# Two-layer trunk: neighborhood attention, short convolution, gated MLPs, final norm

A Trainium2 kernel in Tile, and a series of changes to it. Each change is traced through the code, then its result is given.

The kernel keeps the residual stream in `hT` and walks one flat list of `items`; each item multiplies a chunk of up to eight weight blocks for one 128-wide output tile. `prep_to` loads weight chunks on the sync queue ahead of use, and ScalarE and VectorE split them into high and low float32r parts. TensorE accumulates into a rotating PSUM tile, and the item that reaches `kb == self.nk` calls the phase's evacuation function. Attention steps and all norm statistics but the final norm's are queued with `after(n, fn)` and are traced at the end of a later item, after that item's `ph.run`. The framework orders conflicting accesses to each tile in code order, so in this kernel a read traced before a write is never fed by it.

## The inputs

The reference program's inputs, by name, type and shape:

~~~text
x: float32 [1, 256, 2048]
mix_norm: float32 [2, 2048]
ffn_norm: float32 [2, 2048]
final_norm: float32 [2048]
na_w_qkv: float32 [1, 2048, 6144]
na_rpb: float32 [1, 16, 15, 31]
na_w_o: float32 [1, 2048, 2048]
sc_w_in: float32 [1, 2048, 6144]
sc_conv_w: float32 [1, 3, 2048]
sc_w_out: float32 [1, 2048, 2048]
gqa_w_qkv: float32 [0, 2048, 3072]
gqa_q_norm: float32 [0, 128]
gqa_k_norm: float32 [0, 128]
gqa_w_o: float32 [0, 2048, 2048]
ffn_w_up: float32 [2, 2048, 11264]
ffn_conv_w: float32 [2, 3, 11264]
ffn_conv_b: float32 [2, 11264]
ffn_w_down: float32 [2, 5632, 2048]
~~~

## The kernel

This version passes the check below.

~~~python
from contextlib import ExitStack
import concourse.bass as bass
import concourse.tile as tile
from concourse import mybir
from concourse._compat import with_exitstack
F32 = mybir.dt.float32
F32R = mybir.dt.float32r
AF = mybir.ActivationFunctionType
ALU = mybir.AluOpType
AX = mybir.AxisListType
PSUM = bass.MemoryType.PSUM
P = 128
D = 2048
S = 256
KT = D // P
NH = 16
GRID_W = 64
DFF = 5632
FT = DFF // P
HALF = FT // 2
EPS = 1e-6
QSCALE = float(128 ** -0.5)
CH = 8
AHEAD = 4
C_NORM = 0
C_SC = C_NORM + 5 * KT
C_CW = C_SC + 3 * KT
C_CB = C_CW + 2 * 3 * 2 * FT
C_MASK = C_CB + 2 * 2 * FT
C_ID = C_MASK + GRID_W
C_END = C_ID + P
QKV = [(0, 0), (0, 1)] + [x for h in range(1, NH) for x in ((h, 0), (h, 1), (h - 1, 2))] + [(NH - 1, 2)]
@with_exitstack
def trunk(ctx, tc, xT, par, bias, wqkv, wo, wsc, wscout, wup, wdown, out):
    nc = tc.nc
    cp = ctx.enter_context(tc.tile_pool(name="const", bufs=1))
    wp = ctx.enter_context(tc.tile_pool(name="wts", bufs=1))
    ap_ = ctx.enter_context(tc.tile_pool(name="acts", bufs=1))
    tp = ctx.enter_context(tc.tile_pool(name="tmp", bufs=2))
    pm = ctx.enter_context(tc.tile_pool(name="pm", bufs=4, space=PSUM))
    pa = ctx.enter_context(tc.tile_pool(name="pa", bufs=1, space=PSUM))
    pt = cp.tile([P, C_END], F32, name="pt")
    hT = cp.tile([P, KT, S], F32, name="hT")
    ones = cp.tile([P, P], F32, name="ones")
    rstd = cp.tile([P, S], F32, name="rstd")
    acc = cp.tile([P, S], F32, name="acc")
    NPAD = 6
    pads = [cp.tile([P, S + 2], F32, name=f"pad{i}") for i in range(NPAD)]
    pad_at = [0]
    def next_pad():
        pad_at[0] += 1
        return pads[pad_at[0] % NPAD]
    nc.vector.memset(ones, 1.0)
    for p_ in pads:
        nc.gpsimd.memset(p_, 0.0)
    nc.scalar.dma_start(out=pt[:, :C_SC], in_=par[:, :C_SC])
    ident = pt[:, C_ID:C_ID + P]
    mask = pt[:, C_MASK:C_MASK + GRID_W]
    def norm_g(n, k):
        return pt[:, C_NORM + n * KT + k:C_NORM + n * KT + k + 1]
    items = []
    chunks = []
    prepped = []
    def prep_to(n):
        while len(prepped) < min(n, len(chunks)):
            src, w = chunks[len(prepped)]
            raw = wp.tile([P, CH * P], F32, name="raw", tag="raw", bufs=5)
            hi = wp.tile([P, CH * P], F32R, name="hi", tag="hi", bufs=6)
            lo = wp.tile([P, CH * P], F32R, name="lo", tag="lo", bufs=6)
            nc.sync.dma_start(out=raw[:, :w], in_=src)
            nc.scalar.copy(out=hi[:, :w], in_=raw[:, :w])
            nc.vector.tensor_sub(out=lo[:, :w], in0=raw[:, :w], in1=hi[:, :w].bitcast(F32))
            prepped.append((hi, lo))
    class Phase:
        def __init__(self, w, fts, nk, src, evac, defer=0, kd=1, intro=0):
            self.w, self.nk, self.src, self.evac = w, nk, src, evac
            self.ps = {}
            late = []
            for k0 in range(0, nk if intro else 0, CH // 2):
                for ft in fts[:intro]:
                    items.append((self, ft, len(chunks), k0, k0, k0 + CH // 2))
                    chunks.append((w[ft, :, k0 * P:(k0 + CH // 2) * P], CH // 2 * P))
            fts = fts[intro:]
            for i, ft in enumerate(fts):
                part = i < defer
                for k0 in range(0, nk, CH):
                    k1 = min(k0 + CH, nk)
                    c = len(chunks)
                    chunks.append((w[ft, :, k0 * P:k1 * P], (k1 - k0) * P))
                    cut = max(min(k1, nk - kd), k0) if part else k1
                    if cut > k0:
                        items.append((self, ft, c, k0, k0, cut))
                    if cut < k1:
                        late.append((self, ft, c, k0, cut, k1))
                if i == defer - 1 or (i == len(fts) - 1 and i < defer):
                    items.extend(late)
                    late = []
        def run(self, ft, c, k0, ka, kb):
            hi, lo = prepped[c]
            if ka == 0:
                self.ps[ft] = pm.tile([P, 2 * S], F32, name="mm", tag="mm")
            ps = self.ps[ft]
            for k in range(ka, kb):
                x = self.src[k]
                o = (k - k0) * P
                nc.tensor.matmul(ps, lhsT=hi[:, o:o + P], rhs=x, start=k == 0, stop=False)
                nc.tensor.matmul(ps[:, S:], lhsT=lo[:, o:o + P], rhs=x[:, :S], start=False,
                                 stop=k == self.nk - 1)
            if kb == self.nk:
                self.evac(ft, self.ps.pop(ft))
    later = []
    def after(n, fn):
        later.append((at[0] + n, fn))
    at = [0]
    def split(dst, src):
        nc.scalar.copy(out=dst[:, :S], in_=src)
        nc.vector.tensor_sub(out=dst[:, S:], in0=src, in1=dst[:, :S].bitcast(F32))
    def scaled_split(dst, src, g):
        nc.scalar.activation(dst[:, :S], src, AF.Copy, scale=g)
        nc.vector.scalar_tensor_tensor(out=dst[:, S:], in0=src, scalar=g, in1=dst[:, :S].bitcast(F32),
                                       op0=ALU.mult, op1=ALU.subtract)
    def act_tile():
        return ap_.tile([P, 2 * S], F32R, name="act", tag="act", bufs=HALF)
    def a_tile():
        return ap_.tile([P, 2 * S], F32R, name="a", tag="a", bufs=KT)
    def normed(dst, ps):
        corr = tp.tile([P, S], F32, name="corr", tag="corr", bufs=3)
        nc.scalar.copy(out=corr, in_=ps[:, S:])
        nc.vector.tensor_add(out=corr, in0=ps[:, :S], in1=corr)
        nc.vector.tensor_mul(out=dst, in0=corr, in1=rstd)
    def conv(x, w, b):
        c = tp.tile([P, S], F32, name="conv", tag="conv", bufs=4)
        if b is None:
            nc.scalar.activation(c, x[:, 1:S + 1], AF.Copy, scale=w[1])
        else:
            nc.scalar.activation(c, x[:, 1:S + 1], AF.Identity, scale=w[1], bias=b)
        for tap in (0, 2):
            nc.vector.scalar_tensor_tensor(out=c, in0=x[:, tap:tap + S], scalar=w[tap], in1=c,
                                           op0=ALU.mult, op1=ALU.add)
        return c
    def stats(sums):
        ps = pa.tile([P, S], F32, name="st", tag="st")
        for i, x in enumerate(sums):
            nc.tensor.matmul(ps, lhsT=ones, rhs=x, start=i == 0, stop=i == len(sums) - 1)
        v = tp.tile([P, S], F32, name="v", tag="v", bufs=1)
        r = tp.tile([P, S], F32, name="r", tag="r", bufs=1)
        t = tp.tile([P, S], F32, name="t", tag="t", bufs=1)
        nc.vector.tensor_scalar(out=v, in0=ps, scalar1=1.0 / D, scalar2=EPS, op0=ALU.mult, op1=ALU.add)
        nc.scalar.activation(r, v, AF.Sqrt)
        nc.vector.reciprocal(out=r, in_=r)
        nc.vector.tensor_mul(out=t, in0=r, in1=r)
        nc.vector.scalar_tensor_tensor(out=t, in0=t, scalar=-0.5, in1=v, op0=ALU.mult, op1=ALU.mult)
        nc.vector.scalar_tensor_tensor(out=rstd, in0=t, scalar=1.5, in1=r, op0=ALU.add, op1=ALU.mult)
    def residual(ps, ft):
        nc.vector.tensor_add(out=hT[:, ft, :], in0=ps[:, S:], in1=hT[:, ft, :])
        nc.vector.tensor_add(out=hT[:, ft, :], in0=ps[:, :S], in1=hT[:, ft, :])
    def squares(ft):
        if ft == 0:
            nc.gpsimd.tensor_mul(out=acc, in0=hT[:, ft, :], in1=hT[:, ft, :])
        else:
            q = tp.tile([P, S], F32, name="q", tag="q")
            nc.gpsimd.tensor_mul(out=q, in0=hT[:, ft, :], in1=hT[:, ft, :])
            nc.gpsimd.tensor_add(out=acc, in0=acc, in1=q)
    def to_norm(n, a):
        def evac(ft, ps):
            residual(ps, ft)
            a[ft] = a_tile()
            scaled_split(a[ft], hT[:, ft, :], norm_g(n, ft))
            squares(ft)
            if ft == KT - 1:
                after(1, lambda: stats([acc]))
        return evac
    a0 = [None] * KT
    a1 = [None] * KT
    a2 = [None] * KT
    a3 = [None] * KT
    oT = [None] * NH
    heads = {}
    def qkv_evac(f, ps):
        h, which = QKV[f]
        t = tp.tile([P, S], F32, name=f"n{which}", tag=f"n{which}")
        normed(t, ps)
        heads.setdefault(h, {})[which] = t
        if which == 0:
            b = tp.tile([P, 6 * GRID_W], F32, name="bias", tag="bias")
            nc.gpsimd.dma_start(out=b, in_=bias[:, h, :])
            nc.gpsimd.tensor_add(out=b.rearrange("p (i c) -> p i c", c=GRID_W),
                                 in0=b.rearrange("p (i c) -> p i c", c=GRID_W),
                                 in1=mask.unsqueeze(1).broadcast_to([P, 6, GRID_W]))
            heads[h]["b"] = b
        if which == 1:
            after(2, lambda: scores(h))
        if which == 2:
            after(2, lambda: values(h))
    def scores(h):
        x = heads[h]
        sc = pa.tile([P, 2, S], F32, name="sc", tag="sc")
        for t in range(2):
            nc.tensor.matmul(sc[:, t, :], lhsT=x[0][:, t * P:(t + 1) * P], rhs=x[1], start=True, stop=True)
        s = tp.tile([P, 2, S], F32, name="s", tag="s")
        m = tp.tile([P, 2], F32, name="m", tag="m")
        z = tp.tile([P, 2], F32, name="z", tag="z")
        for t in range(2):
            nc.vector.scalar_tensor_tensor(out=s[:, t, :], in0=sc[:, t, :], scalar=QSCALE,
                                           in1=x["b"][:, (2 - 2 * t) * GRID_W:(6 - 2 * t) * GRID_W],
                                           op0=ALU.mult, op1=ALU.add)
        nc.vector.tensor_reduce(out=m, in_=s, axis=AX.X, op=ALU.max, negate=True)
        for t in range(2):
            nc.scalar.activation(s[:, t, :], s[:, t, :], AF.Exp, bias=m[:, t:t + 1], accum_out=z[:, t:t + 1])
        nc.vector.reciprocal(out=z, in_=z)
        for t in range(2):
            nc.vector.tensor_scalar_mul(s[:, t, :], s[:, t, :], z[:, t:t + 1])
        x["p"] = s
        after(3, lambda: probs(h))
    def values(h):
        x = heads[h]
        tr = pa.tile([P, 2, S], F32, name="tr", tag="tr")
        for t in range(2):
            nc.tensor.transpose(tr[:, 0, t * P:(t + 1) * P], x[2][:, t * P:(t + 1) * P], ident)
        v = tp.tile([P, 2, P], F32, name="vn", tag="vn")
        nc.scalar.copy(out=v, in_=tr[:, 0, :].rearrange("p (t d) -> p t d", d=P))
        x["v"] = v
        if "pT" in x:
            after(1, lambda: mix(h))
    def probs(h):
        x = heads[h]
        tr = pa.tile([P, 2, S], F32, name="tr", tag="tr")
        for k in range(2):
            for t in range(2):
                nc.tensor.transpose(tr[:, k, t * P:(t + 1) * P], x["p"][:, t, k * P:(k + 1) * P], ident)
        pT = tp.tile([P, 2, S], F32, name="pT", tag="pT")
        nc.scalar.copy(out=pT, in_=tr)
        x["pT"] = pT
        if "v" in x:
            after(2, lambda: mix(h))
    def mix(h):
        x = heads.pop(h)
        o = pa.tile([P, S], F32, name="o", tag="o")
        for k in range(2):
            nc.tensor.matmul(o, lhsT=x["v"][:, k, :], rhs=x["pT"][:, k, :], start=k == 0, stop=k == 1)
        oT[h] = act_tile()
        nc.scalar.copy(out=oT[h][:, :S], in_=o)
        nc.vector.tensor_sub(out=oT[h][:, S:], in0=o, in1=oT[h][:, :S].bitcast(F32))
    yT = [None] * KT
    sc_of = {}
    def sc_evac(f, ps):
        j, which = divmod(f, 3)
        w = [pt[:, C_SC + 3 * j + i:C_SC + 3 * j + i + 1] for i in range(3)]
        t = tp.tile([P, S], F32, name=f"n{which}", tag=f"n{which}")
        normed(t, ps)
        if which == 0:
            sc_of["gc"] = t
        elif which == 1:
            pad = next_pad()
            nc.vector.tensor_mul(out=pad[:, 1:S + 1], in0=sc_of["gc"], in1=t)
            sc_of["c"] = conv(pad, w, None)
        else:
            nc.vector.tensor_mul(out=t, in0=t, in1=sc_of["c"])
            yT[j] = act_tile()
            split(yT[j], t)
    glu = {}
    def up_evac(layer, act):
        def evac(f, ps):
            j, which = divmod(f, 2)
            ft = j + which * FT
            w = [pt[:, C_CW + (layer * 2 * FT + ft) * 3 + i:C_CW + (layer * 2 * FT + ft) * 3 + i + 1] for i in range(3)]
            b = pt[:, C_CB + layer * 2 * FT + ft:C_CB + layer * 2 * FT + ft + 1]
            pad = next_pad()
            normed(pad[:, 1:S + 1], ps)
            c = conv(pad, w, b)
            if which == 0:
                g = tp.tile([P, S], F32, name="g", tag="g")
                nc.scalar.activation(g, c, AF.Silu)
                glu["g"] = g
            else:
                nc.vector.tensor_mul(out=c, in0=c, in1=glu["g"])
                act[j % HALF] = act_tile()
                split(act[j % HALF], c)
        return evac
    def half_evac(ft, ps):
        residual(ps, ft)
    def last_evac(ft, ps):
        residual(ps, ft)
        if ft < KT - 1:
            squares(ft)
            nc.scalar.activation(hT[:, ft, :], hT[:, ft, :], AF.Copy, scale=norm_g(4, ft))
            if ft == 0:
                nc.scalar.activation(tp.tile([P, 1], F32, name="m", tag="m"), ones[:, :1], AF.Sqrt)
            return
        q = tp.tile([P, S], F32, name="q", tag="q")
        nc.scalar.activation(q, hT[:, ft, :], AF.Square)
        nc.vector.tensor_scalar_mul(hT[:, ft, :], hT[:, ft, :], norm_g(4, ft))
        stats([acc, q])
        for i in range(0, KT, 2):
            nc.vector.tensor_mul(out=hT[:, i:i + 2, :], in0=hT[:, i:i + 2, :],
                                 in1=rstd.unsqueeze(1).broadcast_to([P, 2, S]))
            (nc.sync if i % 4 else nc.scalar).dma_start(out=out[:, i:i + 2, :], in_=hT[:, i:i + 2, :])
    def mlp(layer, a, evac):
        for half in range(2):
            act = [None] * HALF
            lo = half * HALF
            Phase(wup[layer], [f for j in range(lo, lo + HALF) for f in (2 * j, 2 * j + 1)], KT, a, up_evac(layer, act))
            Phase(wdown[layer, half], range(KT), HALF, act, evac if half else half_evac, defer=2, kd=1)
    Phase(wqkv, range(3 * NH), KT, a0, qkv_evac, intro=3)
    Phase(wo, range(KT), KT, oT, to_norm(1, a1), defer=2, kd=1)
    mlp(0, a1, to_norm(2, a2))
    Phase(wsc, range(3 * KT), KT, a2, sc_evac)
    Phase(wscout, range(KT), KT, yT, to_norm(3, a3))
    mlp(1, a3, last_evac)
    for k in range(0, KT, 2):
        nc.scalar.dma_start(out=hT[:, k:k + 2, :], in_=xT[:, k:k + 2, :])
    nc.gpsimd.dma_start(out=pt[:, C_SC:], in_=par[:, C_SC:])
    first = []
    for i in range(0, KT, 4):
        sq = wp.tile([P, 4, S], F32, name="sq", tag="raw", bufs=5)
        for k in range(i, i + 4, 2):
            nc.gpsimd.tensor_mul(out=sq[:, k - i:k - i + 2, :], in0=hT[:, k:k + 2, :], in1=hT[:, k:k + 2, :])
            for kk in (k, k + 1):
                a0[kk] = a_tile()
                scaled_split(a0[kk], hT[:, kk, :], norm_g(0, kk))
            prep_to(1 + k // 2)
        first.append(sq)
    def first_stats():
        sums = []
        for sq in first:
            x2 = tp.tile([P, S], F32, name="x2", tag="conv", bufs=4)
            nc.vector.tensor_reduce(out=x2, in_=sq.rearrange("p k t -> p t k"), axis=AX.X, op=ALU.add)
            sums.append(x2)
        stats(sums)
    after(8, first_stats)
    for i, (ph, ft, c, k0, ka, kb) in enumerate(items):
        at[0] = i
        prep_to(c + 1 + AHEAD)
        ph.run(ft, c, k0, ka, kb)
        due = [x for x in later if x[0] <= i]
        later[:] = [x for x in later if x[0] > i]
        for _, fn in due:
            fn()
def _tiles(w, cols):
    import numpy as np
    k, n = w.shape
    t = np.asarray(w).reshape(k // P, P, n // P, P).transpose(2, 1, 0, 3)
    return np.ascontiguousarray(t[cols]).reshape(len(cols), P, k)
def kernel(x, mix_norm, ffn_norm, final_norm, na_w_qkv, na_rpb, na_w_o, sc_w_in, sc_conv_w, sc_w_out,
           gqa_w_qkv, gqa_q_norm, gqa_k_norm, gqa_w_o, ffn_w_up, ffn_conv_w, ffn_conv_b, ffn_w_down):
    import numpy as np
    import concourse.bacc as bacc
    from concourse.bass_utils import run_bass_kernel_spmd
    f32 = np.float32
    per = lambda v: np.asarray(v).reshape(-1, P).T
    norms = [mix_norm[0], ffn_norm[0], mix_norm[1], ffn_norm[1], final_norm]
    q = np.arange(P) % GRID_W
    c = np.arange(GRID_W)
    c0 = np.clip(q - 8, 0, GRID_W - 16)[:, None]
    mask = np.where((c >= c0) & (c < c0 + 16), 0.0, -1e30).astype(f32)
    taps = lambda w: np.asarray(w).reshape(3, -1, P).transpose(2, 1, 0).reshape(P, -1)
    par = np.concatenate(
        [per(v) for v in norms]
        + [taps(sc_conv_w[0])]
        + [taps(ffn_conv_w[i]) for i in range(2)]
        + [per(ffn_conv_b[i]) for i in range(2)]
        + [mask, np.eye(P, dtype=f32)], axis=1)
    assert par.shape == (P, C_END)
    dc = np.clip(c[None, :] - c[:, None] + 15, 0, 30)
    rpb = np.asarray(na_rpb)[0]
    low = rpb[:, 5:11][:, :, dc]
    high = rpb[:, 4:10][:, :, dc]
    bias = np.concatenate([low.transpose(2, 0, 1, 3), high.transpose(2, 0, 1, 3)]).reshape(P, NH, 6 * GRID_W)
    qkv = [w * NH + h for h, w in QKV]
    sc = [w * KT + j for j in range(KT) for w in (1, 2, 0)]
    up = [w * FT + j for j in range(FT) for w in range(2)]
    arrays = {
        "xT": np.asarray(x)[0].T.reshape(KT, P, S).transpose(1, 0, 2),
        "par": par,
        "bias": bias,
        "wqkv": _tiles(na_w_qkv[0], qkv),
        "wo": _tiles(na_w_o[0], list(range(KT))),
        "wsc": _tiles(sc_w_in[0], sc),
        "wscout": _tiles(sc_w_out[0], list(range(KT))),
        "wup": np.stack([_tiles(ffn_w_up[i], up) for i in range(2)]),
        "wdown": np.stack([np.stack([_tiles(np.asarray(ffn_w_down[i])[h * HALF * P:(h + 1) * HALF * P], list(range(KT)))
                                     for h in range(2)]) for i in range(2)]),
    }
    nc = bacc.Bacc("TRN2", target_bir_lowering=False, num_devices=1)
    args = []
    ins = {}
    for name, a in arrays.items():
        a = np.ascontiguousarray(a)
        ins[f"in_{name}"] = a
        args.append(nc.dram_tensor(f"in_{name}", a.shape, mybir.dt.from_np(a.dtype), kind="ExternalInput").ap())
    out = nc.dram_tensor("out", (P, KT, S), F32, kind="ExternalOutput").ap()
    with tile.TileContext(nc) as tc:
        trunk(tc, *args, out)
    r = run_bass_kernel_spmd(nc, [ins], core_ids=[0])
    o = r.results[0]["out"]
    return np.ascontiguousarray(o.transpose(1, 0, 2).reshape(D, S).T).reshape(1, S, D)
~~~

## The check

Each version is built for the chip and then run in the instruction-level simulator with its race detector on. The run must end, and the outputs must be finite and agree with the reference within bounds. A version can fail by a data race (a PSUM bank conflict among them), a semaphore race, a deadlock, NaN or inf, wrong values, a read of memory that it has not written, or a refusal by the build. The simulator fills memory that was never written with NaN and refuses most reads of bytes that still belong to an earlier tile. Tile gives a tile its slot at its first write; tiles of one tag take their slots in the order in which the code first writes them, while other ready work may be reordered; a deadlock over slots is found when the kernel is built.

## Change 1, to the kernel above

~~~diff
--- before.py
+++ after.py
@@ -279,29 +279,24 @@
         return evac
     def half_evac(ft, ps):
         residual(ps, ft)
+    fin = cp.tile([P, KT, S], F32, name="fin") if False else None
     def last_evac(ft, ps):
         residual(ps, ft)
-        if ft < KT - 1:
-            squares(ft)
-            nc.scalar.activation(hT[:, ft, :], hT[:, ft, :], AF.Copy, scale=norm_g(4, ft))
-            if ft == 0:
-                nc.scalar.activation(tp.tile([P, 1], F32, name="m", tag="m"), ones[:, :1], AF.Sqrt)
-            return
-        q = tp.tile([P, S], F32, name="q", tag="q")
-        nc.scalar.activation(q, hT[:, ft, :], AF.Square)
-        nc.vector.tensor_scalar_mul(hT[:, ft, :], hT[:, ft, :], norm_g(4, ft))
-        stats([acc, q])
-        for i in range(0, KT, 2):
-            nc.vector.tensor_mul(out=hT[:, i:i + 2, :], in0=hT[:, i:i + 2, :],
-                                 in1=rstd.unsqueeze(1).broadcast_to([P, 2, S]))
-            (nc.sync if i % 4 else nc.scalar).dma_start(out=out[:, i:i + 2, :], in_=hT[:, i:i + 2, :])
+        squares(ft)
+        nc.scalar.activation(hT[:, ft, :], hT[:, ft, :], AF.Copy, scale=norm_g(4, ft))
+        if ft == KT - 1:
+            stats([acc])
+            for i in range(0, KT, 4):
+                nc.vector.tensor_mul(out=hT[:, i:i + 4, :], in0=hT[:, i:i + 4, :],
+                                     in1=rstd.unsqueeze(1).broadcast_to([P, 4, S]))
+                nc.sync.dma_start(out=out[:, i:i + 4, :], in_=hT[:, i:i + 4, :])
     def mlp(layer, a, evac):
         for half in range(2):
             act = [None] * HALF
             lo = half * HALF
             Phase(wup[layer], [f for j in range(lo, lo + HALF) for f in (2 * j, 2 * j + 1)], KT, a, up_evac(layer, act))
             Phase(wdown[layer, half], range(KT), HALF, act, evac if half else half_evac, defer=2, kd=1)
-    Phase(wqkv, range(3 * NH), KT, a0, qkv_evac, intro=3)
+    Phase(wqkv, range(3 * NH), KT, a0, qkv_evac)
     Phase(wo, range(KT), KT, oT, to_norm(1, a1), defer=2, kd=1)
     mlp(0, a1, to_norm(2, a2))
     Phase(wsc, range(3 * KT), KT, a2, sc_evac)
~~~

The change replaces `last_evac` with one path that scales each tile, calls `stats([acc])` and stores four k-tiles at a time, and it drops `intro=3` from the `wqkv` phase. Two things are to be checked: whether `rstd` is written by `first_stats` before the first `normed` of `qkv_evac` reads it, and whether `acc` holds all `KT` unscaled squares when the final `stats` reads it.

Without `intro`, `Phase.__init__` cuts each `wqkv` tile by `range(0, nk, CH)` with `nk` 16 and `CH` 8. Tile `f` therefore owns items `2f` and `2f + 1`, and `qkv_evac` runs inside item `2f + 1`. The kept line `after(8, first_stats)` is called while `at[0]` is 0. The item loop runs due functions after `ph.run`, so `stats` is traced at the end of item 8. `rstd` has no memset, and `stats` is its only writer.

Item 1 thus traces `nc.vector.tensor_mul(out=dst, in0=corr, in1=rstd)` before any write of `rstd`, and items 3, 5 and 7 do the same. Dependencies follow code order, so the write in item 8 waits for these reads and cannot supply them.

In `last_evac`, `squares(0)` writes `acc`, tiles 1 to 15 add to it, and each `squares(ft)` stands before the in-place `AF.Copy`. The final `stats([acc])` follows `squares(15)`, so `acc` is complete. The version already breaks in item 1, where `normed` reads an unwritten `rstd`.

Verdict: it reads memory that it has not written, or goes out of bounds.

Result: the version read memory that it had not written, or went out of bounds.

~~~text
RuntimeError: Attempt to read data for sbuf tensor rstd_76 (id: 9) accessed memory that's uninitialized
~~~

## Change 2, to the kernel above

~~~diff
--- before.py
+++ after.py
@@ -177,8 +177,8 @@
     oT = [None] * NH
     heads = {}
     def qkv_evac(f, ps):
-        h, which = QKV[f]
-        t = tp.tile([P, S], F32, name=f"n{which}", tag=f"n{which}")
+        h, which = divmod(f, 3)
+        t = tp.tile([P, S], F32, name="qkv"[which] + "T", tag="qkv"[which] + "T")
         normed(t, ps)
         heads.setdefault(h, {})[which] = t
         if which == 0:
@@ -189,9 +189,9 @@
                                  in1=mask.unsqueeze(1).broadcast_to([P, 6, GRID_W]))
             heads[h]["b"] = b
         if which == 1:
-            after(2, lambda: scores(h))
+            after(1, lambda: scores(h))
         if which == 2:
-            after(2, lambda: values(h))
+            after(1, lambda: values(h))
     def scores(h):
         x = heads[h]
         sc = pa.tile([P, 2, S], F32, name="sc", tag="sc")
~~~

The change makes `qkv_evac` take head and role from `divmod(f, 3)`, gives its tiles the tags `qT`, `kT` and `vT`, and runs `scores` and `values` one item sooner. Two things are to be checked: whether `divmod(f, 3)` names the tile that the host's `qkv` list places at `f`, and whether the added tags fit in SBUF beside `n0`, `n1` and `n2`.

The host still builds `qkv = [w * NH + h for h, w in QKV]`, and `QKV` starts (0, 0), (0, 1), (1, 0). At `f` = 2 the host places the query of head 1, while `divmod(2, 3)` names the value of head 0. The names disagree, which would give wrong attention, but only once instructions execute.

Pool `tmp` is sized while building. Its tags per partition are `corr` 3 KiB, `conv` 4, `v`, `r` and `t` 3 together, `q` 2, `bias` 3, `s` 4, `vn` 2, `pT` 4, `g` 2, and `n0` to `n2` 6, plus the small `m` and `z`. That is just over 33 KiB. `sc_evac` still uses `n0` to `n2`, so `qT`, `kT` and `vT` add three tags of two 1 KiB slots, and the total passes 39 KiB.

Pool `const` holds about 28.5 KiB, `wts` 20 + 24 + 24 = 68, and `acts` (22 + 16) × 2 = 76. The Trainium skill's SBUF page gives about 208 KiB usable, so about 35 KiB remain. `tmp` does not fit, and the build stops before any wrong head is computed.

Verdict: the build refuses it.

Result: the version was refused by the build.

~~~text
ValueError: Not enough space for pool "tmp" with 39.125 kb per partition, max_allocated=0 in MemoryType.SB. There was 35.15625 kb per partition left
  Pool allocated at kernel.py:39
  line 393, in kernel: trunk(tc, *args, out)
~~~

## Change 3, to the kernel above

~~~diff
--- before.py
+++ after.py
@@ -279,22 +279,17 @@
         return evac
     def half_evac(ft, ps):
         residual(ps, ft)
+    fin = cp.tile([P, KT, S], F32, name="fin") if False else None
     def last_evac(ft, ps):
         residual(ps, ft)
-        if ft < KT - 1:
-            squares(ft)
-            nc.scalar.activation(hT[:, ft, :], hT[:, ft, :], AF.Copy, scale=norm_g(4, ft))
-            if ft == 0:
-                nc.scalar.activation(tp.tile([P, 1], F32, name="m", tag="m"), ones[:, :1], AF.Sqrt)
-            return
-        q = tp.tile([P, S], F32, name="q", tag="q")
-        nc.scalar.activation(q, hT[:, ft, :], AF.Square)
-        nc.vector.tensor_scalar_mul(hT[:, ft, :], hT[:, ft, :], norm_g(4, ft))
-        stats([acc, q])
-        for i in range(0, KT, 2):
-            nc.vector.tensor_mul(out=hT[:, i:i + 2, :], in0=hT[:, i:i + 2, :],
-                                 in1=rstd.unsqueeze(1).broadcast_to([P, 2, S]))
-            (nc.sync if i % 4 else nc.scalar).dma_start(out=out[:, i:i + 2, :], in_=hT[:, i:i + 2, :])
+        squares(ft)
+        nc.scalar.activation(hT[:, ft, :], hT[:, ft, :], AF.Copy, scale=norm_g(4, ft))
+        if ft == KT - 1:
+            stats([acc])
+            for i in range(0, KT, 4):
+                nc.vector.tensor_mul(out=hT[:, i:i + 4, :], in0=hT[:, i:i + 4, :],
+                                     in1=rstd.unsqueeze(1).broadcast_to([P, 4, S]))
+                nc.sync.dma_start(out=out[:, i:i + 4, :], in_=hT[:, i:i + 4, :])
     def mlp(layer, a, evac):
         for half in range(2):
             act = [None] * HALF
~~~

The change gives `last_evac` one path for all tiles, with the last square also summed into `acc`, and stores the output in groups of four k-tiles on the sync queue. Two things are to be checked: whether `squares` reads each `hT` tile before the in-place scaling overwrites it, and whether `acc` contains every tile's squares when `stats([acc])` reads it.

For each `ft` the code order is `residual(ps, ft)`, `squares(ft)`, then the `AF.Copy` activation that writes `hT[:, ft, :]` in place. `squares` reads that slice in one GpSimd `tensor_mul`, whose output goes to `acc` or to a `q` tile. The activation overwrites bytes that this multiply reads, so the framework makes ScalarE wait for it. Every square is taken from the unscaled residual.

The last `wdown` phase uses `defer=2`, which inserts the late items of tiles 0 and 1 directly after their early ones. Evacuations therefore come in the order 0 to 15. `squares(0)` overwrites the old `acc`, and tiles 1 to 15 each add one `q`. At `ft == KT - 1` the call `stats([acc])` follows the fifteenth addition, and its single matmul has start and stop both true.

The four `tensor_mul` calls then read the new `rstd` and the scaled slices, and each DMA reads a group after its multiply. At the head of the kernel `intro=3` is kept: the first `normed` is in item 9, and `first_stats` ends item 8.

Verdict: it passes the check.

Result: the version passed the check.

## Change 4, to the kernel above

~~~diff
--- before.py
+++ after.py
@@ -29,7 +29,6 @@
 C_MASK = C_CB + 2 * 2 * FT
 C_ID = C_MASK + GRID_W
 C_END = C_ID + P
-QKV = [(0, 0), (0, 1)] + [x for h in range(1, NH) for x in ((h, 0), (h, 1), (h - 1, 2))] + [(NH - 1, 2)]
 @with_exitstack
 def trunk(ctx, tc, xT, par, bias, wqkv, wo, wsc, wscout, wup, wdown, out):
     nc = tc.nc
@@ -53,7 +52,7 @@
     nc.vector.memset(ones, 1.0)
     for p_ in pads:
         nc.gpsimd.memset(p_, 0.0)
-    nc.scalar.dma_start(out=pt[:, :C_SC], in_=par[:, :C_SC])
+    nc.scalar.dma_start(out=pt, in_=par)
     ident = pt[:, C_ID:C_ID + P]
     mask = pt[:, C_MASK:C_MASK + GRID_W]
     def norm_g(n, k):
@@ -72,15 +71,10 @@
             nc.vector.tensor_sub(out=lo[:, :w], in0=raw[:, :w], in1=hi[:, :w].bitcast(F32))
             prepped.append((hi, lo))
     class Phase:
-        def __init__(self, w, fts, nk, src, evac, defer=0, kd=1, intro=0):
+        def __init__(self, w, fts, nk, src, evac, defer=0, kd=1, start=None):
             self.w, self.nk, self.src, self.evac = w, nk, src, evac
             self.ps = {}
             late = []
-            for k0 in range(0, nk if intro else 0, CH // 2):
-                for ft in fts[:intro]:
-                    items.append((self, ft, len(chunks), k0, k0, k0 + CH // 2))
-                    chunks.append((w[ft, :, k0 * P:(k0 + CH // 2) * P], CH // 2 * P))
-            fts = fts[intro:]
             for i, ft in enumerate(fts):
                 part = i < defer
                 for k0 in range(0, nk, CH):
@@ -149,8 +143,9 @@
         nc.scalar.activation(r, v, AF.Sqrt)
         nc.vector.reciprocal(out=r, in_=r)
         nc.vector.tensor_mul(out=t, in0=r, in1=r)
-        nc.vector.scalar_tensor_tensor(out=t, in0=t, scalar=-0.5, in1=v, op0=ALU.mult, op1=ALU.mult)
-        nc.vector.scalar_tensor_tensor(out=rstd, in0=t, scalar=1.5, in1=r, op0=ALU.add, op1=ALU.mult)
+        nc.vector.tensor_mul(out=t, in0=t, in1=v)
+        nc.vector.tensor_scalar(out=t, in0=t, scalar1=-0.5, scalar2=1.5, op0=ALU.mult, op1=ALU.add)
+        nc.vector.tensor_mul(out=rstd, in0=r, in1=t)
     def residual(ps, ft):
         nc.vector.tensor_add(out=hT[:, ft, :], in0=ps[:, S:], in1=hT[:, ft, :])
         nc.vector.tensor_add(out=hT[:, ft, :], in0=ps[:, :S], in1=hT[:, ft, :])
@@ -177,7 +172,7 @@
     oT = [None] * NH
     heads = {}
     def qkv_evac(f, ps):
-        h, which = QKV[f]
+        h, which = divmod(f, 3)
         t = tp.tile([P, S], F32, name=f"n{which}", tag=f"n{which}")
         normed(t, ps)
         heads.setdefault(h, {})[which] = t
@@ -189,9 +184,9 @@
                                  in1=mask.unsqueeze(1).broadcast_to([P, 6, GRID_W]))
             heads[h]["b"] = b
         if which == 1:
-            after(2, lambda: scores(h))
+            after(1, lambda: scores(h))
         if which == 2:
-            after(2, lambda: values(h))
+            after(1, lambda: values(h))
     def scores(h):
         x = heads[h]
         sc = pa.tile([P, 2, S], F32, name="sc", tag="sc")
@@ -211,7 +206,7 @@
         for t in range(2):
             nc.vector.tensor_scalar_mul(s[:, t, :], s[:, t, :], z[:, t:t + 1])
         x["p"] = s
-        after(3, lambda: probs(h))
+        after(2, lambda: probs(h))
     def values(h):
         x = heads[h]
         tr = pa.tile([P, 2, S], F32, name="tr", tag="tr")
@@ -220,8 +215,6 @@
         v = tp.tile([P, 2, P], F32, name="vn", tag="vn")
         nc.scalar.copy(out=v, in_=tr[:, 0, :].rearrange("p (t d) -> p t d", d=P))
         x["v"] = v
-        if "pT" in x:
-            after(1, lambda: mix(h))
     def probs(h):
         x = heads[h]
         tr = pa.tile([P, 2, S], F32, name="tr", tag="tr")
@@ -231,8 +224,7 @@
         pT = tp.tile([P, 2, S], F32, name="pT", tag="pT")
         nc.scalar.copy(out=pT, in_=tr)
         x["pT"] = pT
-        if "v" in x:
-            after(2, lambda: mix(h))
+        after(1, lambda: mix(h))
     def mix(h):
         x = heads.pop(h)
         o = pa.tile([P, S], F32, name="o", tag="o")
@@ -301,33 +293,29 @@
             lo = half * HALF
             Phase(wup[layer], [f for j in range(lo, lo + HALF) for f in (2 * j, 2 * j + 1)], KT, a, up_evac(layer, act))
             Phase(wdown[layer, half], range(KT), HALF, act, evac if half else half_evac, defer=2, kd=1)
-    Phase(wqkv, range(3 * NH), KT, a0, qkv_evac, intro=3)
+    Phase(wqkv, range(3 * NH), KT, a0, qkv_evac)
     Phase(wo, range(KT), KT, oT, to_norm(1, a1), defer=2, kd=1)
     mlp(0, a1, to_norm(2, a2))
     Phase(wsc, range(3 * KT), KT, a2, sc_evac)
     Phase(wscout, range(KT), KT, yT, to_norm(3, a3))
     mlp(1, a3, last_evac)
-    for k in range(0, KT, 2):
-        nc.scalar.dma_start(out=hT[:, k:k + 2, :], in_=xT[:, k:k + 2, :])
-    nc.gpsimd.dma_start(out=pt[:, C_SC:], in_=par[:, C_SC:])
+    for i in range(0, KT, 4):
+        nc.scalar.dma_start(out=hT[:, i:i + 4, :], in_=xT[:, i:i + 4, :])
+        if i == 0:
+            prep_to(1)
+    for i in range(0, KT, 4):
+        for k in range(i, i + 4):
+            a0[k] = a_tile()
+            scaled_split(a0[k], hT[:, k, :], norm_g(0, k))
+        prep_to(1 + i // 4)
     first = []
     for i in range(0, KT, 4):
         sq = wp.tile([P, 4, S], F32, name="sq", tag="raw", bufs=5)
-        for k in range(i, i + 4, 2):
-            nc.gpsimd.tensor_mul(out=sq[:, k - i:k - i + 2, :], in0=hT[:, k:k + 2, :], in1=hT[:, k:k + 2, :])
-            for kk in (k, k + 1):
-                a0[kk] = a_tile()
-                scaled_split(a0[kk], hT[:, kk, :], norm_g(0, kk))
-            prep_to(1 + k // 2)
-        first.append(sq)
-    def first_stats():
-        sums = []
-        for sq in first:
-            x2 = tp.tile([P, S], F32, name="x2", tag="conv", bufs=4)
-            nc.vector.tensor_reduce(out=x2, in_=sq.rearrange("p k t -> p t k"), axis=AX.X, op=ALU.add)
-            sums.append(x2)
-        stats(sums)
-    after(8, first_stats)
+        x2 = tp.tile([P, S], F32, name="x2", tag="conv", bufs=4)
+        nc.scalar.activation(sq, hT[:, i:i + 4, :], AF.Square)
+        nc.vector.tensor_reduce(out=x2, in_=sq.rearrange("p k t -> p t k"), axis=AX.X, op=ALU.add)
+        first.append(x2)
+    after(0, lambda: stats(first))
     for i, (ph, ft, c, k0, ka, kb) in enumerate(items):
         at[0] = i
         prep_to(c + 1 + AHEAD)
@@ -366,7 +354,7 @@
     low = rpb[:, 5:11][:, :, dc]
     high = rpb[:, 4:10][:, :, dc]
     bias = np.concatenate([low.transpose(2, 0, 1, 3), high.transpose(2, 0, 1, 3)]).reshape(P, NH, 6 * GRID_W)
-    qkv = [w * NH + h for h, w in QKV]
+    qkv = [w * NH + h for h in range(NH) for w in range(3)]
     sc = [w * KT + j for j in range(KT) for w in (1, 2, 0)]
     up = [w * FT + j for j in range(FT) for w in range(2)]
     arrays = {
~~~

The change loads `pt` in one DMA, orders the qkv tiles head by head, removes `intro`, reschedules the attention steps, and rewrites the first statistics and the `rstd` arithmetic. Two things are to be checked: whether `x["v"]` and `x["pT"]` both exist whenever the now unguarded `mix` runs, and whether `stats(first)` writes `rstd` before the first `normed` reads it.

Tile `f` evacuates in item `2f + 1`, and both `divmod(f, 3)` and the new host list give `f = 3h + w`. The key of head `h` arrives in item `6h + 3`, so `scores(h)` ends item `6h + 4` and queues `probs(h)` for item `6h + 6`. The value arrives in item `6h + 5` and queues `values(h)` for item `6h + 6` too. Both run at the end of that item, setting `x["pT"]` and `x["v"]`, and `probs` queues `mix(h)` for item `6h + 7`. Both entries exist by then. For head 15 `mix` ends item 97, and `wo` first reads `oT[15]` in its late item 100.

The call `after(0, lambda: stats(first))` is made with `at[0]` at 0, so it is due at the end of item 0. The first `normed` belongs to `f` = 0 in item 1, after `rstd` is written. The four `x2` tiles fill the four `conv` slots, and no other `conv` tile is claimed before `up_evac`. The rewritten arithmetic still yields r · (1.5 − 0.5 · v · r²).

Verdict: it passes the check.

Result: the version passed the check.

## Change 5, on top of change 4

~~~diff
--- before.py
+++ after.py
@@ -132,10 +132,9 @@
             nc.vector.scalar_tensor_tensor(out=c, in0=x[:, tap:tap + S], scalar=w[tap], in1=c,
                                            op0=ALU.mult, op1=ALU.add)
         return c
-    def stats(sums):
+    def stats():
         ps = pa.tile([P, S], F32, name="st", tag="st")
-        for i, x in enumerate(sums):
-            nc.tensor.matmul(ps, lhsT=ones, rhs=x, start=i == 0, stop=i == len(sums) - 1)
+        nc.tensor.matmul(ps, lhsT=ones, rhs=acc, start=True, stop=True)
         v = tp.tile([P, S], F32, name="v", tag="v", bufs=1)
         r = tp.tile([P, S], F32, name="r", tag="r", bufs=1)
         t = tp.tile([P, S], F32, name="t", tag="t", bufs=1)
@@ -163,7 +162,7 @@
             scaled_split(a[ft], hT[:, ft, :], norm_g(n, ft))
             squares(ft)
             if ft == KT - 1:
-                after(1, lambda: stats([acc]))
+                after(2, stats)
         return evac
     a0 = [None] * KT
     a1 = [None] * KT
@@ -271,22 +270,17 @@
         return evac
     def half_evac(ft, ps):
         residual(ps, ft)
+    fin = cp.tile([P, KT, S], F32, name="fin") if False else None
     def last_evac(ft, ps):
         residual(ps, ft)
-        if ft < KT - 1:
-            squares(ft)
-            nc.scalar.activation(hT[:, ft, :], hT[:, ft, :], AF.Copy, scale=norm_g(4, ft))
-            if ft == 0:
-                nc.scalar.activation(tp.tile([P, 1], F32, name="m", tag="m"), ones[:, :1], AF.Sqrt)
-            return
-        q = tp.tile([P, S], F32, name="q", tag="q")
-        nc.scalar.activation(q, hT[:, ft, :], AF.Square)
-        nc.vector.tensor_scalar_mul(hT[:, ft, :], hT[:, ft, :], norm_g(4, ft))
-        stats([acc, q])
-        for i in range(0, KT, 2):
-            nc.vector.tensor_mul(out=hT[:, i:i + 2, :], in0=hT[:, i:i + 2, :],
-                                 in1=rstd.unsqueeze(1).broadcast_to([P, 2, S]))
-            (nc.sync if i % 4 else nc.scalar).dma_start(out=out[:, i:i + 2, :], in_=hT[:, i:i + 2, :])
+        squares(ft)
+        nc.scalar.activation(hT[:, ft, :], hT[:, ft, :], AF.Copy, scale=norm_g(4, ft))
+        if ft == KT - 1:
+            stats()
+            for i in range(0, KT, 4):
+                nc.vector.tensor_mul(out=hT[:, i:i + 4, :], in0=hT[:, i:i + 4, :],
+                                     in1=rstd.unsqueeze(1).broadcast_to([P, 4, S]))
+                nc.sync.dma_start(out=out[:, i:i + 4, :], in_=hT[:, i:i + 4, :])
     def mlp(layer, a, evac):
         for half in range(2):
             act = [None] * HALF
@@ -308,14 +302,9 @@
             a0[k] = a_tile()
             scaled_split(a0[k], hT[:, k, :], norm_g(0, k))
         prep_to(1 + i // 4)
-    first = []
-    for i in range(0, KT, 4):
-        sq = wp.tile([P, 4, S], F32, name="sq", tag="raw", bufs=5)
-        x2 = tp.tile([P, S], F32, name="x2", tag="conv", bufs=4)
-        nc.scalar.activation(sq, hT[:, i:i + 4, :], AF.Square)
-        nc.vector.tensor_reduce(out=x2, in_=sq.rearrange("p k t -> p t k"), axis=AX.X, op=ALU.add)
-        first.append(x2)
-    after(0, lambda: stats(first))
+    for i in range(KT):
+        squares(i)
+    after(4, stats)
     for i, (ph, ft, c, k0, ka, kb) in enumerate(items):
         at[0] = i
         prep_to(c + 1 + AHEAD)
~~~

The change makes `stats` read only `acc`, builds the first sums with `squares`, delays the `stats` calls in the item loop, and gives `last_evac` one path for all tiles. Two things are to be checked: whether `after(4, stats)` writes `rstd` before the first `qkv_evac` reads it, and whether `after(2, stats)` in `to_norm` updates `rstd` before the next phase's first evacuation.

`after(4, stats)` is called while `at[0]` is still 0, so `stats` becomes due at the end of item 4. Each `wqkv` tile takes two items, and `qkv_evac` for `f` = 0 runs inside item 1, for `f` = 1 inside item 3. Both go through `normed`, whose last line multiplies by `in1=rstd`. `rstd` is allocated without a memset and written only by the last line of `stats`. The `squares` loop fills `acc` early, but `acc` alone does not produce `rstd`. The read in item 1 therefore precedes every write, and code order makes the later write wait for it.

In `to_norm`, let the evacuation of tile 15 fall in item `i`. The next phase has `nk` 16, so its first tile occupies items `i + 1` and `i + 2`, and its evacuation runs inside `ph.run` of item `i + 2`. `after(2, stats)` is served only after that `ph.run`. This first evacuation would use the previous norm's `rstd`, a second fault that gives wrong values.

That fault lies after the whole `wqkv` phase. The unwritten `rstd` in item 1 is met first.

Verdict: it reads memory that it has not written, or goes out of bounds.

Result: the version read memory that it had not written, or went out of bounds.

~~~text
RuntimeError: Attempt to read data for sbuf tensor rstd_76 (id: 9) accessed memory that's uninitialized
~~~

## Change 6, on top of change 4

~~~diff
--- before.py
+++ after.py
@@ -315,7 +315,7 @@
         nc.scalar.activation(sq, hT[:, i:i + 4, :], AF.Square)
         nc.vector.tensor_reduce(out=x2, in_=sq.rearrange("p k t -> p t k"), axis=AX.X, op=ALU.add)
         first.append(x2)
-    after(0, lambda: stats(first))
+    after(1, lambda: stats(first))
     for i, (ph, ft, c, k0, ka, kb) in enumerate(items):
         at[0] = i
         prep_to(c + 1 + AHEAD)
~~~

The change moves the first `stats(first)` call from the end of item 0 to the end of item 1. Two things are to be checked: whether the `x2` tiles in `first` keep their `conv` slots until `stats` has read them, and whether `rstd` is written before the first `normed` call in `qkv_evac` reads it.

The list `first` holds four `x2` tiles with `tag="conv", bufs=4`, one for each `i` in 0, 4, 8 and 12. The only other user of that tag is `conv`, called from `up_evac` and `sc_evac`. Those evacuations come after the 96 `wqkv` items and all of `wo`. Waiting one more item leaves every `x2` in its slot until the `stats` matmuls have read it.

`after(1, lambda: stats(first))` is called with `at[0]` at 0, so its entry is due at index 1. The loop body calls `ph.run(ft, c, k0, ka, kb)` first, and collects `due` functions only afterwards. A `wqkv` tile has chunks at `k0` 0 and 8, so item 1 carries `kb` = 16 for `f` = 0. Inside that `ph.run`, `self.evac` reaches `qkv_evac` and then `normed`.

`normed` reads `rstd` in its closing `tensor_mul`. `rstd` has no memset and no writer except `stats`, which is traced later in the same pass of the loop. The read comes first in code order, so it meets memory that nothing has written.

Verdict: it reads memory that it has not written, or goes out of bounds.

Result: the version read memory that it had not written, or went out of bounds.

~~~text
RuntimeError: Attempt to read data for sbuf tensor rstd_76 (id: 9) accessed memory that's uninitialized
~~~

## Change 7, on top of change 4

~~~diff
--- before.py
+++ after.py
@@ -173,7 +173,7 @@
     heads = {}
     def qkv_evac(f, ps):
         h, which = divmod(f, 3)
-        t = tp.tile([P, S], F32, name=f"n{which}", tag=f"n{which}")
+        t = tp.tile([P, S], F32, name="qkv"[which] + "T", tag="qkv"[which] + "T")
         normed(t, ps)
         heads.setdefault(h, {})[which] = t
         if which == 0:
@@ -271,22 +271,17 @@
         return evac
     def half_evac(ft, ps):
         residual(ps, ft)
+    fin = cp.tile([P, KT, S], F32, name="fin") if False else None
     def last_evac(ft, ps):
         residual(ps, ft)
-        if ft < KT - 1:
-            squares(ft)
-            nc.scalar.activation(hT[:, ft, :], hT[:, ft, :], AF.Copy, scale=norm_g(4, ft))
-            if ft == 0:
-                nc.scalar.activation(tp.tile([P, 1], F32, name="m", tag="m"), ones[:, :1], AF.Sqrt)
-            return
-        q = tp.tile([P, S], F32, name="q", tag="q")
-        nc.scalar.activation(q, hT[:, ft, :], AF.Square)
-        nc.vector.tensor_scalar_mul(hT[:, ft, :], hT[:, ft, :], norm_g(4, ft))
-        stats([acc, q])
-        for i in range(0, KT, 2):
-            nc.vector.tensor_mul(out=hT[:, i:i + 2, :], in0=hT[:, i:i + 2, :],
-                                 in1=rstd.unsqueeze(1).broadcast_to([P, 2, S]))
-            (nc.sync if i % 4 else nc.scalar).dma_start(out=out[:, i:i + 2, :], in_=hT[:, i:i + 2, :])
+        squares(ft)
+        nc.scalar.activation(hT[:, ft, :], hT[:, ft, :], AF.Copy, scale=norm_g(4, ft))
+        if ft == KT - 1:
+            stats([acc])
+            for i in range(0, KT, 4):
+                nc.vector.tensor_mul(out=hT[:, i:i + 4, :], in0=hT[:, i:i + 4, :],
+                                     in1=rstd.unsqueeze(1).broadcast_to([P, 4, S]))
+                nc.sync.dma_start(out=out[:, i:i + 4, :], in_=hT[:, i:i + 4, :])
     def mlp(layer, a, evac):
         for half in range(2):
             act = [None] * HALF
~~~

The change gives the `qkv_evac` tiles the tags `qT`, `kT` and `vT`, and gives `last_evac` one path that sums all squares in `acc` and stores four k-tiles at a time. Two things are to be checked: whether all pools still fit in SBUF with these tags beside `n0`, `n1` and `n2`, and whether `acc` holds all unscaled squares when `stats([acc])` reads it.

`sc_evac` still allocates with `tag=f"n{which}"`, so `n0`, `n1` and `n2` keep their slots in `tmp`. `qT`, `kT` and `vT` are three further tags of two `[P, S]` F32 slots, 2 KiB per partition each and 6 KiB together. The other tags are `corr` 3 KiB, `conv` 4, `v`, `r` and `t` 3, `q` 2, `bias` 3, `s` 4, `vn` 2, `pT` 4 and `g` 2. With 6 for `n0` to `n2` and the small `m` and `z`, the pool stood just above 33 KiB and now needs more than 39.

The other SBUF pools take about 28.5 KiB in `const`, 68 in `wts` and 76 in `acts`, about 172.5 in all. The Trainium skill's SBUF page puts usable space at about 208 KiB per partition, which leaves about 35. The pool cannot be placed, and the build refuses it.

In `last_evac`, `squares(ft)` precedes each in-place scaling, `squares(0)` resets `acc`, and `stats([acc])` follows `squares(15)`. That place is in order, but no instruction of it gets to run.

Verdict: the build refuses it.

Result: the version was refused by the build.

~~~text
ValueError: Not enough space for pool "tmp" with 39.125 kb per partition, max_allocated=0 in MemoryType.SB. There was 35.15625 kb per partition left
  Pool allocated at kernel.py:38
  line 376, in kernel: trunk(tc, *args, out)
~~~

## Change 8, on top of change 4

~~~diff
--- before.py
+++ after.py
@@ -271,22 +271,17 @@
         return evac
     def half_evac(ft, ps):
         residual(ps, ft)
+    fin = cp.tile([P, KT, S], F32, name="fin") if False else None
     def last_evac(ft, ps):
         residual(ps, ft)
-        if ft < KT - 1:
-            squares(ft)
-            nc.scalar.activation(hT[:, ft, :], hT[:, ft, :], AF.Copy, scale=norm_g(4, ft))
-            if ft == 0:
-                nc.scalar.activation(tp.tile([P, 1], F32, name="m", tag="m"), ones[:, :1], AF.Sqrt)
-            return
-        q = tp.tile([P, S], F32, name="q", tag="q")
-        nc.scalar.activation(q, hT[:, ft, :], AF.Square)
-        nc.vector.tensor_scalar_mul(hT[:, ft, :], hT[:, ft, :], norm_g(4, ft))
-        stats([acc, q])
-        for i in range(0, KT, 2):
-            nc.vector.tensor_mul(out=hT[:, i:i + 2, :], in0=hT[:, i:i + 2, :],
-                                 in1=rstd.unsqueeze(1).broadcast_to([P, 2, S]))
-            (nc.sync if i % 4 else nc.scalar).dma_start(out=out[:, i:i + 2, :], in_=hT[:, i:i + 2, :])
+        squares(ft)
+        nc.scalar.activation(hT[:, ft, :], hT[:, ft, :], AF.Copy, scale=norm_g(4, ft))
+        if ft == KT - 1:
+            stats([acc])
+            for i in range(0, KT, 4):
+                nc.vector.tensor_mul(out=hT[:, i:i + 4, :], in0=hT[:, i:i + 4, :],
+                                     in1=rstd.unsqueeze(1).broadcast_to([P, 4, S]))
+                nc.sync.dma_start(out=out[:, i:i + 4, :], in_=hT[:, i:i + 4, :])
     def mlp(layer, a, evac):
         for half in range(2):
             act = [None] * HALF
~~~

The change replaces the two branches of `last_evac` with one path that squares and scales every tile, then normalizes and stores `hT` four k-tiles at a time. Two things are to be checked: whether `acc` includes the square of tile `KT - 1` before `stats([acc])` reads it, and whether each `hT` group is scaled by both `norm_g` and the final `rstd` before its DMA reads it.

`last_evac` calls `squares(ft)` unconditionally, and the test `ft == KT - 1` comes after it. For tile 15, GpSimd multiplies `hT[:, 15, :]` into a `q` tile and adds `q` to `acc`, and only then is the `stats([acc])` matmul traced. That matmul reads `acc`, so it waits for the addition. Tiles evacuate from 0 to 15: `squares(0)` overwrites `acc` and fifteen additions follow. Each square reads its slice before the `AF.Copy` activation writes it, and the framework orders that write after the read.

The activation with `scale=norm_g(4, ft)` runs once per tile, so all sixteen slices carry their gain when tile 15 ends. `stats` then writes `rstd`. The loop `range(0, KT, 4)` has four trips, whose slices cover k-tiles 0 to 15 once each. In every trip the `tensor_mul` reads four scaled slices and `rstd`, and the `nc.sync.dma_start` reads the same bytes of `hT` that the multiply has just written. The store therefore waits for both factors.

Verdict: it passes the check.

Result: the version passed the check.

## Change 9, on top of change 8

~~~diff
--- before.py
+++ after.py
@@ -52,7 +52,7 @@
     nc.vector.memset(ones, 1.0)
     for p_ in pads:
         nc.gpsimd.memset(p_, 0.0)
-    nc.scalar.dma_start(out=pt, in_=par)
+    nc.scalar.dma_start(out=pt[:, :C_SC], in_=par[:, :C_SC])
     ident = pt[:, C_ID:C_ID + P]
     mask = pt[:, C_MASK:C_MASK + GRID_W]
     def norm_g(n, k):
@@ -71,7 +71,7 @@
             nc.vector.tensor_sub(out=lo[:, :w], in0=raw[:, :w], in1=hi[:, :w].bitcast(F32))
             prepped.append((hi, lo))
     class Phase:
-        def __init__(self, w, fts, nk, src, evac, defer=0, kd=1, start=None):
+        def __init__(self, w, fts, nk, src, evac, defer=0, kd=1, intro=0):
             self.w, self.nk, self.src, self.evac = w, nk, src, evac
             self.ps = {}
             late = []
~~~

The change limits the initial parameter DMA to the columns of `pt` below `C_SC` and renames the `start` parameter of `Phase.__init__` to `intro`. Two things are to be checked: whether every column of `pt` from `C_SC` on, including `mask` and `ident`, is written before it is read, and whether every `Phase` call builds its intended items with `intro` in the signature.

`C_SC` is `5 * KT` = 80, and `C_END` comes to 1024. The only DMA into `pt` now fills columns 0 to 79. The version it starts from loaded the whole tile with this one line and contains no other write to `pt`, so columns 80 to 1023 stay unwritten. The gains from `norm_g` lie in columns 0 to 79 and are present. `mask` occupies columns 832 to 895 and `ident` columns 896 to 1023.

The first read past column 79 is in item 1. There `qkv_evac` for `f` = 0 has `which == 0`, loads the bias, and issues `nc.gpsimd.tensor_add` with `in1=mask.unsqueeze(1)`. `rstd` was written at the end of item 0, so `normed` passes before it. The mask read meets memory that nothing has filled; `ident` and the convolution taps would follow.

The signature change alters no item. The body of `Phase.__init__` uses neither `start` nor `intro`, and the `Phase` calls pass only `defer` and `kd` by keyword. The missing columns of `pt` decide the outcome.

Verdict: it reads memory that it has not written, or goes out of bounds.

Result: the version read memory that it had not written, or went out of bounds.

~~~text
RuntimeError: Attempt to read data for sbuf tensor pt_73 (id: 6) accessed memory that's uninitialized
~~~
